# A change to a kernel

A Trainium2 kernel in raw Bass. Each change is traced through the code before it is run; then its result is given, and at the end why.

## The inputs

From the reference program:

~~~python
D_MODEL = 2048
BATCH = 1
SEQ = 512
DEPTH = 1
HEAD_DIM = 64
N_HEADS_A = 16
N_HEADS_B = 16
N_KV_B = 2
REP_B = N_HEADS_B // N_KV_B
D_A = N_HEADS_A * HEAD_DIM
D_B = N_HEADS_B * HEAD_DIM
D_KV_B = N_KV_B * HEAD_DIM
D_MIX = D_A + D_B
IN_COLS = 3 * D_A + D_B + 2 * D_KV_B
N_ALIBI = N_HEADS_A + N_HEADS_B
DILATED_CFG = ((128, 1), (512, 4), (2048, 16))
SWA_WINDOW = 128
BLK = 128
D_FF = -(-(8 * D_MODEL) // (3 * 256)) * 256
EPS = 1e-6
kernel_name = "hybrid_dilated_swa_sink_alibi"
_drawn_inputs = setup_inputs
def setup_inputs(seed: int = 0) -> dict:
    key = jax.random.key(seed)
    ks = jax.random.split(key, 12)
    f32 = jnp.float32
    x = jax.random.normal(ks[0], (BATCH, SEQ, D_MODEL), f32)
    attn_norm = 1.0 + 0.05 * jax.random.normal(ks[1], (DEPTH, D_MODEL), f32)
    w_in = jax.random.normal(ks[2], (DEPTH, D_MODEL, IN_COLS), f32) * D_MODEL ** -0.5
    sinks = 0.5 * jax.random.normal(ks[3], (DEPTH, N_HEADS_B), f32)
    out_norm_a = 1.0 + 0.05 * jax.random.normal(ks[4], (DEPTH, D_A), f32)
    out_norm_b = 1.0 + 0.05 * jax.random.normal(ks[5], (DEPTH, D_B), f32)
    w_out = jax.random.normal(ks[6], (DEPTH, D_MIX, D_MODEL), f32) * D_MIX ** -0.5
    ffn_norm = 1.0 + 0.05 * jax.random.normal(ks[7], (DEPTH, D_MODEL), f32)
    w_gate = jax.random.normal(ks[8], (DEPTH, D_MODEL, D_FF), f32) * D_MODEL ** -0.5
    w_up = jax.random.normal(ks[9], (DEPTH, D_MODEL, D_FF), f32) * D_MODEL ** -0.5
    w_down = jax.random.normal(ks[10], (DEPTH, D_FF, D_MODEL), f32) * D_FF ** -0.5
    final_norm = 1.0 + 0.05 * jax.random.normal(ks[11], (D_MODEL,), f32)
    return {"x": x, "attn_norm": attn_norm, "w_in": w_in, "sinks": sinks,
            "out_norm_a": out_norm_a, "out_norm_b": out_norm_b, "w_out": w_out,
            "ffn_norm": ffn_norm, "w_gate": w_gate, "w_up": w_up, "w_down": w_down,
            "final_norm": final_norm}
def setup_inputs(seed=0):
    import zlib
    import numpy as np
    out = dict(_drawn_inputs(seed))
    spreads = {}
    factors = {}
    for name, (base, spread) in spreads.items():
        noise = np.random.default_rng([zlib.crc32(name.encode()), seed]).standard_normal(out[name].shape)
        drawn = base * np.exp(spread * noise) if base else spread * noise
        out[name] = __import__('jax').numpy.asarray(drawn.astype(out[name].dtype))
    for name, factor in factors.items():
        out[name] = (out[name] * factor).astype(out[name].dtype)
    return out
~~~

## The kernel

This version passes the check below. Parts that the changes do not touch are left out, as marked.

~~~python
import numpy as np
import concourse.bass as bass
from concourse import mybir
from concourse.alu_op_type import AluOpType as ALU
ACT = mybir.ActivationFunctionType
AX_X = mybir.AxisListType.X
F32 = mybir.dt.float32
F32R = mybir.dt.float32r
BYTES = 4
P = 128
SEQ = 512
D = 2048
# ... lines 13 to 17 left out
FF = 5632
EPS = 1e-6
NT = SEQ // P
KD = D // P
NC = D // SEQ
# ... lines 23 to 31 left out
U_OUT = U_PAIR + 16 * PAIRS
U_DOWN = U_OUT + 64
TILES = FF // P
# ... lines 35 to 41 left out
DOUBLES = KD // 4
QUAD = 7
HALF = SEQ // 2
RING_T = 3
ALL_T = DOUBLES * TILES
FIRST = [(0, 0), (0, 1), (0, 2), (1, 0), (1, 1), (0, 3), (1, 2), (1, 3)]
LOOP_G = 6
BANK_Q, BANK_K, BANK_V = 0, 1, 4
BANK_S = (2, 3)
BANK_PT, BANK_O = 5, 7
BANK_G = (0, 4, 6, 1)
BANK_X = (2, 3, 5, 7)
BANK_SET = (BANK_G, BANK_X)
START_SPLITS = ([(0, 0), (0, 1)], [(0, 2)], [(0, 3), (1, 0)], [(1, 1)])
FIRST_SQ = 4 * (NC - 1)
LAST = [(t, n) for n in range(NC) for t in (0, 1)] + [(t, n) for t in (2, 3) for n in range(NC)]
# ... lines 58 to 63 stand in the diff
E_A = {b: (e, k0) for b, _, _, k0, _, e in S_A}
E_B = {b: (e, k0) for b, _, _, k0, _, e in S_B}
PT_A = [[(0, (0, 1, 2, 3), 0)], [(1, (1, 2, 3), 0), (3, (3,), 384)], [(2, (2, 3), 0)]]
PT_B = [[(0, (0, 1), 0), (1, (1, 2), 256)], [(2, (2, 3), 0), (3, (3,), 256)]]
ROUNDS = 10
HEAD = [("A", 0, 0), ("A", 1, 3), ("B", 0, 6), ("B", 1, 8)]
def build(nc, x, attn_norm, w_in, sinks, out_norm_a, out_norm_b, w_out, ffn_norm,
          w_gate, w_up, w_down, final_norm, c_dist, c_lnm, c_band, c_slope, c_ident, x_mid, gu_mid, out):
    spot = [(nc.sbuf_base + 63) // 64 * 64]
    def sb(name, shape, dt=F32, at=None):
        place = spot[0] if at is None else at
        size = int(np.prod(shape[1:])) * BYTES
        t = nc.alloc_sbuf_tensor_at(name, shape, dt, offset=place)
        if at is None:
            spot[0] = place + (size + 31) // 32 * 32
        assert place + size <= nc.sbuf_usable_end, name
        ends[name] = place + size
        return t
# ... lines 82 to 101 left out
    place_x = spot[0]
# ... lines 103 to 107 left out
    place_g = spot[0]
# ... lines 109 to 134 left out
    T_SIZE, RAW_SIZE, S_SIZE = 14336, 9216, 7168
    place_t1 = place_x + 8192
    place_raw1, place_raw0 = place_t1 + T_SIZE, place_t1 + T_SIZE + RAW_SIZE
    place_s = place_raw0 + RAW_SIZE
    place_act2 = place_att
    place_s4 = place_att + 16384
    place_t0 = place_s4 + 2 * T_SIZE
    place_ez = place_t0 + T_SIZE
    x_mix = [sb(f"x_mix{n}", [P, NT, SEQ], at=place_x + 8192 * ((n + 1) % NC)) for n in range(NC)]
    y_a = sb("y_a", [P, NT, D], at=place_y)
# ... lines 145 to 164 stand in the diff
    down_lo = sb("down_lo", [P, CHUNK, SEQ], F32R, at=place_s + 16384)
    x_res = sb("x_res", [P, NT, D], at=place_s + 32768)
    g_fin = sb("g_fin", [P, D], at=place_att)
    o_fin = sb("o_fin", [P, NC, SEQ], at=place_att + 8192)
    last_hi = sb("last_hi", [P, 12, SEQ], F32R, at=place_att + 16384)
    last_lo = sb("last_lo", [P, 12, SEQ], F32R, at=place_att + 40960)
    bank = [nc.alloc_psum_tensor(f"bank{i}", [P, 512], F32) for i in range(8)]
    def sem(name):
        return nc.alloc_semaphore(name)
    raw_loaded = [sem(f"raw_loaded{i}") for i in range(RING)]
    w_hi_done, w_lo_done, w_used = sem("w_hi_done"), sem("w_lo_done"), sem("w_used")
    x_loaded = [sem(f"x_loaded{i}") for i in range(2 * NC)]
    x_again = [sem(f"x_again{i}") for i in range(NC)]
    consts_loaded, ident_loaded, ones_done, gains_loaded = sem("consts_loaded"), sem("ident_loaded"), sem("ones_done"), sem("gains_loaded")
    xt_ready, xt_hi_done, xt_lo_done = sem("xt_ready"), sem("xt_hi_done"), sem("xt_lo_done")
    sq_done, sq_last_done, total_done, mean_done, inv_done = sem("sq_done"), sem("sq_last_done"), sem("total_done"), sem("mean_done"), sem("inv_done")
    wide_done, rbc_ready, rbc_done = sem("wide_done"), sem("rbc_ready"), sem("rbc_done")
    acc_taken, gains_turned, gains_done = sem("acc_taken"), sem("gains_turned"), sem("gains_done")
    qa_hi_done, qa_lo_done = sem("qa_hi_done"), sem("qa_lo_done")
    ka_hi_done, ka_lo_done = sem("ka_hi_done"), sem("ka_lo_done")
    qb_hi_done, qb_lo_done = sem("qb_hi_done"), sem("qb_lo_done")
    kb_hi_done, kb_lo_done = sem("kb_hi_done"), sem("kb_lo_done")
    vt_ready, va_hi_done, va_lo_done = sem("vt_ready"), sem("va_hi_done"), sem("va_lo_done")
    vbt_ready, vb_all_done = sem("vbt_ready"), sem("vb_all_done")
    vb_hi_done, vb_lo_done, zero_done = sem("vb_hi_done"), sem("vb_lo_done"), sem("zero_done")
    k_rest_zero = sem("k_rest_zero")
    s_ready, bias_done, low_done, sunk = sem("s_ready"), sem("bias_done"), sem("low_done"), sem("sunk")
    exp_done, sink_done, den_done, inv_den_done = sem("exp_done"), sem("sink_done"), sem("den_done"), sem("inv_den_done")
    p_ready, pt_ready, pt_hi_done, pt_lo_done = sem("p_ready"), sem("pt_ready"), sem("pt_hi_done"), sem("pt_lo_done")
    pv_done, o_low_done, o_sq_done, o_taken, sq_added = sem("pv_done"), sem("o_low_done"), sem("o_sq_done"), sem("o_taken"), sem("sq_added")
    ssq_ready, act_hi_done, act_lo_done = sem("ssq_ready"), sem("act_hi_done"), sem("act_lo_done")
    grp_ready, grp_taken, y_done = sem("grp_ready"), sem("grp_taken"), sem("y_done")
    gs_done, silu_done, act_done = sem("gs_done"), sem("silu_done"), sem("act_done")
    x_spilled = [sem(f"x_spilled{n}") for n in range(NC)]
    x_back = [sem(f"x_back{n}") for n in range(NC)]
# ... lines 200 to 207 stand in the diff
    scaled, stored = sem("scaled"), sem("stored")
    last_ready, gained, scaled_act = sem("last_ready"), sem("gained"), sem("scaled_act")
    w_in2, w_out2 = w_in[0], w_out[0]
    w_gate2, w_up2, w_down2 = w_gate[0], w_up[0], w_down[0]
    x2, out2 = x[0], out[0]
    gain_rows = probs[0]
    G_ATTN, G_FFN, G_OUT = 0, KD, 2 * KD
# ... lines 215 to 230 left out
    def with_bank(blocks, i):
        return max(j for j, b in enumerate(blocks) if b[1] == blocks[i][1]) + 1
    def wait_group(eng, group, t, last_unit):
        if t < NT - 1:
            eng.wait_ge(grp_ready, 3 * group + t + 1)
        else:
            eng.wait_ge(w_used, last_unit + 1)
    def place_of(i, j):
# ... lines 239 to 244 stand in the diff
        for dst, w in ((t_raw[r][:, 0:2, :, :], w_gate2), (t_raw[r][:, 7:9, :, :], w_up2)):
            yield (dst.rearrange("p j q c -> p (j q) c"),
                   w[512 * d:512 * (d + 1), bass.ds(g * P, P)].rearrange("(k p) c -> p k c", p=P))
    @block.sync
    def _(sp):
        def load(u4, s, src, first=False):
            if not first:
                sp.wait_ge(w_lo_done, 4 * u4 - 3 + s)
            dst = raw[:, s, :]
            if len(src.shape) == 3:
                dst = dst.rearrange("p (k c) -> p k c", c=P)
            sp.dma_start(dst, src).then_inc(raw_loaded[s], 16)
        def tall(w, j, col):
            return w[512 * j:512 * (j + 1), bass.ds(col, P)].rearrange("(k p) c -> p k c", p=P)
        sp.dma_start(ident[:, :], c_ident).then_inc(ident_loaded, 16)
        for n in range(2 * NC):
            cols = slice(256 * n, 256 * (n + 1))
            sp.dma_start(x_first[:, :, cols], x2[:, cols].rearrange("(t p) c -> p t c", p=P)).then_inc(x_loaded[n], 16)
# ... lines 263 to 270 left out
        with sp.Fori(0, 2) as g:
            for n in range(NC):
                for k in range(4):
                    load(U_OUT // 4 + 4 * g + n, k, w_out2[bass.ds(g * 512 + P * k, P), 512 * n:512 * (n + 1)])
        for n in range(NC):
            for k in range(8):
                load((U_OUT + 32 + 8 * n + k) // 4, k % 4, w_out2[D_A + P * k:D_A + P * (k + 1), 512 * n:512 * (n + 1)])
        def load_double(i, j):
            r = j % RING_T
            g, d = place_of(i, j)
            loads = list(double_loads(r, g, d))
# ... lines 282 to 291 stand in the diff
        for j in range(3, 8):
            load_double(0, j)
# ... lines 294 to 311 stand in the diff
            load_down(0, s)
        for k in (1, 2):
            sp.wait_ge(t_lo_done, ALL_T - 1)
            load_gu(0, k)
# ... lines 316 to 322 stand in the diff
                sp.wait_ge(t_used, ALL_T)
                load_gu(0, s + 1)
            if s in (8, 11, 18, 25):
                n = (8, 11, 18, 25).index(s)
# ... lines 327 to 338 stand in the diff
                if 8 <= s < 16:
                    load_gu(i + 1, s - 8)
        for s in range(32):
            load_down(CHUNKS - 1, s)
            if 8 <= s < 12:
                load_gu(CHUNKS, s - 8)
        for n in range(NC):
            for k in range(4):
                load(U_LAST // 4 + n, k, w_down2[FF - 512 + P * k:FF - 512 + P * (k + 1), 512 * n:512 * (n + 1)])
        for t in range(NT - 1):
            sp.wait_ge(scaled, t + 1)
            sp.dma_start(out2[P * t:P * (t + 1), :], x_res[:, t, :]).then_inc(stored, 16)
        sp.wait_ge(scaled, NT)
        sp.dma_start(out2[P * (NT - 1):SEQ, 0:D // 2], x_res[:, NT - 1, 0:D // 2]).then_inc(stored, 16)
        sp.wait_ge(stored, 16 * (NT + 1))
    @block.tensor
    def _(pe):
# ... lines 356 to 359 left out
        def turn_x(k):
# ... lines 361 to 363 left out
            for t in range(NT):
                mm = nc.tensor.transpose(b[:, P * t:P * (t + 1)], x_first[:, t, P * k:P * (k + 1)], ident[:, :])
            mm.then_inc(xt_ready, 1)
        def turn_mix(n):
            pe.wait_ge(grp_taken, 4 * (G_MIX + n) + 4)
            for q in range(NT):
                b = mix_bank(n, q)
                for t in range(NT):
                    mm = nc.tensor.transpose(b[:, P * t:P * (t + 1)], x_mix[n][:, t, P * q:P * (q + 1)], ident[:, :])
                mm.then_inc(xt_ready, 1)
        def spread_r(wide, count, b):
            pe.wait_ge(wide_done, count)
            for t in range(NT):
                mm = nc.tensor.matmul(bank[b][:, P * t:P * (t + 1)], wide[:, t, :], ident[:, :], start=True, stop=True)
            mm.then_inc(rbc_ready, 1)
        def tall_unit(u4, j, b, hh, hl):
            pe.wait_ge(w_lo_done, 4 * u4 + j + 1)
            for k in range(4):
                ws = slice(P * k, P * (k + 1))
                mm = three(bank[b][:, :], w_hi[:, j, ws], w_lo[:, j, ws], hh[:, 4 * j + k, :], hl[:, 4 * j + k, :],
# ... lines 384 to 390 left out
        def out_unit(g, s):
# ... lines 392 to 395 left out
            for t in range(NT):
# ... lines 397 to 400 left out
                mm = wide_products(t, bank[BANK_G[t]], act_hi[:, k, :], act_lo[:, k, :], k, k, k == 0, k == 3)
                if k == 3 and t < NT - 1:
                    mm.then_inc(grp_ready, 1)
            mm.then_inc(w_used, 1)
        def mix_unit(n, k):
# ... lines 406 to 409 left out
            for t in range(NT):
# ... lines 411 to 414 left out
                mm = wide_products(t, mix_bank(n, t), ah, al, k, k % 4, k == 0, k == 7)
                if k == 7 and t < NT - 1:
                    mm.then_inc(grp_ready, 1)
            mm.then_inc(w_used, 1)
        def double(j):
            r, (gj, d) = j % RING_T, place_of(0, j)
            pe.wait_ge(t_lo_done, j + 1)
            for q in range(2):
                sh, sl = s_hi[2 * d + q], s_lo[2 * d + q]
                for ti, si, which, h in PRODUCTS:
                    b = bank[BANK_SET[gj % 2][which]][:, HALF * h:HALF * (h + 1)]
# ... lines 426 to 431 stand in the diff
            pe.wait_ge(w_lo_done, U_DOWN + 32 * i + s + 1)
# ... lines 433 to 440 stand in the diff
                if k == 7 and t < NT - 1:
                    mm.then_inc(grp_ready, 1)
            mm.then_inc(w_used, 1)
        def scores(a, h, blocks):
            kind, odd, _ = HEAD[h]
            q, kh, kl = q_both[kind][odd], k_both[kind][odd], k_lo[kind][odd]
            for b, bk, c0, k0, keys, _ in blocks:
                qs, ks, s = slice(P * b, P * (b + 1)), slice(k0, k0 + keys), bank[bk][:, c0:c0 + keys]
                nc.tensor.matmul(s, q[:, qs], kh[:, ks], start=True, stop=False, skip_group_check=True)
                nc.tensor.matmul(s, q[:, qs], kl[:, ks], start=False, stop=True,
                                 skip_group_check=True).then_inc(s_ready, 1)
        def turn_p(a, h, r):
            kind, _, r0 = HEAD[h]
# ... lines 454 to 458 left out
            for kb, qbs, c0 in (PT_A if kind == "A" else PT_B)[r]:
                for n, qb in enumerate(qbs):
                    e, k0 = where[qb]
                    e += P * kb - k0
                    mm = nc.tensor.transpose(bank[BANK_PT][:, c0 + P * n:c0 + P * (n + 1)],
                                             probs[h % 2][:, e:e + P], ident[:, :])
            mm.then_inc(pt_ready, 1)
        def weigh_v(a, h, r):
# ... lines 467 to 472 left out
            for i, (kb, qbs, c0) in enumerate(rounds[r]):
# ... lines 474 to 477 left out
                mm = nc.tensor.matmul(o, v, pt_lo[:, buf, c0:c0 + n], start=False,
                                      stop=r == len(rounds) - 1 and i == len(rounds[r]) - 1, skip_group_check=True)
            mm.then_inc(pv_done, 1)
        def turn_v():
            for t in range(NT):
                mm = nc.tensor.transpose(bank[BANK_O][:, P * t:P * (t + 1)], proj[0][:, P * t:P * (t + 1)], ident[:, :])
            return mm
        def attend(s, a, kv):
            first = isinstance(a, int) and a == 0
# ... lines 487 to 599 left out
        for g in range(2):
            for s in range(16):
# ... lines 602 to 604 left out
                if g == 1 and s == 2:
                    pe.wait_ge(sq_added, 2 * PAIRS)
                    pe.wait_ge(pt_lo_done, ROUNDS * PAIRS)
                    for i, kind in enumerate("AB"):
                        for t in range(NT):
                            mm = nc.tensor.matmul(bank[BANK_PT][:, 4 * i + t:4 * i + t + 1],
                                                  sq_sum[kind][:, P * t:P * (t + 1)], ones[:, 0:1], start=True, stop=True)
                    mm.then_inc(ssq_ready, 1)
# ... lines 613 to 616 left out
                    turn_mix(n - 1)
        pe.wait_ge(s_raw_done, 30)
        for j in range(ALL_T):
            g, d = place_of(0, j)
            if g < 2:
# ... lines 622 to 637 stand in the diff
            for s in range(32):
                down_unit(i, s)
        for m, (t, n) in enumerate(LAST):
            if m % 2 and m < 8:
                continue
            todo = [(m, t), (m + 1, t + 1)] if m < 8 else [(m, t)]
            for k in range(4):
# ... lines 645 to 648 left out
                for mi, ti in todo:
# ... lines 650 to 655 left out
                    mm = three(b[:, :], down_hi[:, k, ts], down_lo[:, k, ts], wh, wl, k == 0, k == 3)
                    if k == 3:
                        mm.then_inc(last_ready, 1)
    @block.scalar
    def _(act):
        def split(u4, s, wait_slot=True):
            act.wait_ge(raw_loaded[s], 16 * (u4 + 1))
            if wait_slot:
                act.wait_ge(w_used, 4 * u4 + s - 3)
            nc.scalar.activation(w_hi[:, s, :], raw[:, s, :], ACT.Copy).then_inc(w_hi_done, 1)
# ... lines 666 to 701 left out
        def pt_high(a, h, r):
            kind, _, r0 = HEAD[h]
# ... lines 704 to 803 left out
        for dst, src in ((dist, c_dist), (lnm, c_lnm), (band, c_band), (slope, c_slope), (sink, sinks[0, :].partition_broadcast(P))):
# ... lines 805 to 819 left out
        def act_high(g, k):
# ... lines 821 to 823 left out
            dst = act_hi if g < 3 else act2_hi
            nc.scalar.activation(dst[:, k, :], o_t[:, 4 * g + k, :], ACT.Copy,
                                 scale=gains[:, G_OUT + 4 * g + k:G_OUT + 4 * g + k + 1]).then_inc(act_hi_done, 1)
        def s_high(j):
            act.wait_ge(s_sum_done, 3 * (j + 1))
            nc.scalar.activation(s_hi[j][:, :, :].rearrange("p a c -> p (a c)"),
                                 s_raws[j == 5][:, 2:9, :].rearrange("p a c -> p (a c)"), ACT.Copy).then_inc(s_hi_done, 1)
        def s_gained(j):
            n, q = j // 2, j % 2
            k = 4 * n + q
            act.wait_ge(xt_ready, KD + k + 3)
            if j == 5:
                act.wait_ge(x_spilled[0], 16)
                act.wait_ge(x_spilled[1], 16)
# ... lines 838 to 841 left out
            for slot, b, half, g in ((8, top, 0, g0), (7, top, 1, g0), (1, low, 0, g1), (0, low, 1, g1),
                                     (2, low, 1, neg_gain[:, k + 2:k + 3])):
                nc.scalar.activation(s_raws[j == 5][:, slot, :], b[:, HALF * half:HALF * (half + 1)], ACT.Copy, scale=g).then_inc(s_raw_done, 1)
        def spill_mix(n):
            act.wait_ge(grp_taken, 4 * (G_MIX + n) + 4)
            act.dma_start(x_mid[:, 512 * n:512 * (n + 1)].rearrange("(t p) c -> p t c", p=P), x_mix[n][:, :, :]).then_inc(x_spilled[n], 16)
        def t_high(i, j):
            r = j % RING_T
            act.wait_ge(t_sum_done, 2 * (24 * i + j) + 2)
            if not (isinstance(i, int) and i == 0 and j < RING_T):
# ... lines 852 to 864 stand in the diff
        for k in range(4):
            act_high(0, k)
        for g in range(2):
            for s in range(16):
                split(*ahead(U_OUT // 4 + 4 * g + s // 4, s % 4))
                if g == 0:
                    if s == 1:
                        for n in range(NC):
# ... lines 873 to 884 left out
        for n in range(NC):
            for k in range(8):
# ... lines 887 to 903 left out
                if n == 3 and k == 3:
# ... lines 905 to 909 left out
                    for r in range(2):
                        for dst, src in double_loads(r, 0, r):
                            act.dma_start(dst, src).then_inc(t_loaded[r], 16)
# ... lines 913 to 917 left out
        act.wait_ge(w_used, U_DOWN)
# ... lines 919 to 925 left out
        x_square(x_mix[NC - 1], NC - 1, junk[:, :], FIRST_SQ)
        for j in range(5, 8):
            t_high(0, j)
        def six_groups(i):
            for j in range(8, 32):
# ... lines 931 to 943 stand in the diff
        def silu(i, k):
            act.wait_ge(gs_done, 8 * i + k + 1)
            nc.scalar.activation(gu_s[k][:, 0, :], gu_s[k][:, 0, :], ACT.Silu).then_inc(silu_done, 1)
        def down_high(i, k):
            act.wait_ge(act_done, 8 * i + k + 1)
            if isinstance(i, int) and i == 0:
                act.wait_ge(t_used, ALL_T - 2)
            else:
                act.wait_ge(w_used, U_DOWN + 32 * (i - 1) + 24 + k + 1)
            nc.scalar.activation(down_hi[:, k, :], gu_s[k][:, 0, :], ACT.Copy).then_inc(act_hi_done, 1)
        def ahead_down(i, s):
            split(U_DOWN // 4 + 8 * i + (s + AHEAD) // 4, (s + AHEAD) % 4)
        def down(i, next_tiles):
            first = isinstance(i, int) and i == 0
            for s in range(32):
                ahead_down(i, s)
                if s == 0 and not first:
                    down_high(i, CHUNK - 1)
                if first and s + 2 < CHUNK:
# ... lines 963 to 970 stand in the diff
                    down_high(i + 1, s - 25)
                if first and s == 10:
# ... lines 973 to 986 stand in the diff
        down(CHUNKS - 1, 4)
        def squares_of(m0, count):
            for m in range(m0, m0 + count):
# ... lines 990 to 996 stand in the diff
        for j in range(4, 16):
            act.wait_ge(raw_loaded[j % 4], 16 * (U_LAST // 4 + j // 4 + 1))
            nc.scalar.activation(last_hi[:, j - 4, :], raw[:, j % 4, :], ACT.Copy).then_inc(w_hi_done, 1)
            if j in (9, 13):
# ... lines 1001 to 1004 left out
        act.wait_ge(gained, NC)
# ... lines 1006 to 1008 left out
        act.dma_start(out2[P * (NT - 1):SEQ, D // 2:D], x_res[:, NT - 1, D // 2:D]).then_inc(stored, 16)
    @block.vector
    def _(dve):
        def split(u4, s):
            dve.wait_ge(w_hi_done, 4 * u4 + s + 1)
            nc.vector.tensor_tensor(w_lo[:, s, :], raw[:, s, :], w_hi[:, s, :].bitcast(F32), ALU.subtract).then_inc(w_lo_done, 1)
# ... lines 1015 to 1039 left out
        def set_bias(a, h):
            kind, odd, _ = HEAD[h]
# ... lines 1042 to 1069 left out
        def pt_low(a, h, r):
            kind, _, r0 = HEAD[h]
# ... lines 1072 to 1209 left out
        def act_low(g, k):
            dst, hi = (act_lo, act_hi) if g < 3 else (act2_lo, act2_hi)
# ... lines 1212 to 1228 left out
        def add_a(n):
# ... lines 1230 to 1232 left out
            for t in range(NT):
                xt = x_mix[n][:, t, :]
                nc.vector.scalar_tensor_tensor(xt, y_a[:, t, 512 * n:512 * (n + 1)], inv[:, t:t + 1], xt,
                                               ALU.mult, ALU.add).then_inc(y_done, 1)
        def s_sums(j):
            dve.wait_ge(s_raw_done, 5 * (j + 1))
            nc.vector.tensor_tensor(s_raws[j == 5][:, 3:5, :], s_raws[j == 5][:, 1:9:7, :], s_raws[j == 5][:, 0:1, :].broadcast_to([P, 2, HALF]), ALU.add).then_inc(s_sum_done, 1)
            nc.vector.tensor_tensor(s_raws[j == 5][:, 5:7, :], s_raws[j == 5][:, 7:9, :], s_raws[j == 5][:, 0:2, :], ALU.subtract).then_inc(s_sum_done, 1)
            dve.wait_ge(s_sum_done, 3 * j + 2)
            nc.vector.scalar_tensor_tensor(s_raws[j == 5][:, 7, :], s_raws[j == 5][:, 8, :], -1.0, s_raws[j == 5][:, 7, :], ALU.mult, ALU.subtract).then_inc(s_sum_done, 1)
        def s_low(j):
            dve.wait_ge(s_hi_done, j + 1)
            nc.vector.tensor_tensor(s_lo[j][:, :, :], s_raws[j == 5][:, 2:9, :], s_hi[j][:, :, :].bitcast(F32), ALU.subtract).then_inc(s_lo_done, 1)
        def t_sums(i, j):
            r = j % RING_T
            x = t_raw[r][:, :, :, :].rearrange("p a q c -> p a (q c)")
            dve.wait_ge(t_loaded[r], 32 * (8 * i + j // RING_T + 1))
            nc.vector.tensor_tensor(x[:, 2:6, :].rearrange("p (a b) c -> p a b c", b=2),
                                    x[:, 0:9:8, :].unsqueeze(2).broadcast_to([P, 2, 2, HALF]),
                                    x[:, 1:8:6, :].unsqueeze(1).broadcast_to([P, 2, 2, HALF]), ALU.add).then_inc(t_sum_done, 1)
            nc.vector.tensor_tensor(x[:, 6, :], x[:, 7, :], x[:, 1, :], ALU.subtract).then_inc(t_sum_done, 1)
        def t_low(i, j):
            r = j % RING_T
            dve.wait_ge(t_hi_done, 24 * i + j + 1)
# ... lines 1257 to 1277 stand in the diff
            for s in range(16):
                split(*ahead(U_OUT // 4 + 4 * g + s // 4, s % 4))
                if g == 0:
                    if s == 0:
# ... lines 1282 to 1289 left out
                if g == 1 and s == 3:
                    dve.wait_ge(ssq_ready, 1)
                    nc.vector.tensor_scalar(mean[:, :], bank[BANK_PT][:, 0:8], 1.0 / D_A, EPS, ALU.mult, ALU.add).then_inc(mean_done, 1)
# ... lines 1293 to 1341 left out
                t_low(0, j - 1)
        def six_groups(i):
            for j in range(8, 32):
                t_sums(i, j)
# ... lines 1346 to 1356 stand in the diff
                    dve.wait_ge(inv_done, 3)
# ... lines 1358 to 1370 stand in the diff
        def gate_times_up(i, k):
            dve.wait_ge(silu_done, 8 * i + k + 1)
            nc.vector.tensor_tensor(gu_s[k][:, 0, :], gu_s[k][:, 0, :], gu_s[k][:, 1, :], ALU.mult).then_inc(act_done, 1)
        def down_low(i, k):
            low_half(down_lo[:, k, :], gu_s[k][:, 0, :], down_hi[:, k, :], act_hi_done, 16 + 8 * i + k + 1, act_lo_done)
        def ahead_down(i, s):
            split(U_DOWN // 4 + 8 * i + (s + AHEAD) // 4, (s + AHEAD) % 4)
        def add_down(i, n, t):
# ... lines 1379 to 1381 left out
            wait_group(dve, G_DOWN + 4 * i + n, t, U_DOWN + 32 * i + 8 * n + 7)
            nc.vector.scalar_tensor_tensor(x_res[:, t, cols], mix_bank(n, t)[:, :], r2_sign[:, t:t + 1], x_res[:, t, cols],
                                           ALU.mult, ALU.add).then_inc(grp_taken, 1)
        def down(i, next_tiles):
            first = isinstance(i, int) and i == 0
            for s in range(32):
                ahead_down(i, s)
                if s == 0 and not first:
                    down_low(i, CHUNK - 1)
                if first and s + 4 < CHUNK:
                    gate_scaled(0, s + 4)
                if first and s + 3 < CHUNK:
                    gate_times_up(0, s + 3)
# ... lines 1395 to 1402 stand in the diff
                            add_down(i, s // 8 - 1, t)
                        elif not first:
                            add_down(i - 1, NC - 1, t)
                if 12 <= s < 12 + next_tiles:
                    gate_scaled(i + 1, s - 12)
                if 14 <= s < 14 + next_tiles:
# ... lines 1409 to 1426 stand in the diff
        down(CHUNKS - 1, 4)
        split(U_LAST // 4, AHEAD)
        for t in range(NT):
            add_down(CHUNKS - 1, NC - 1, t)
        dve.wait_ge(gfin_loaded, 16)
        def add_last(m):
            t, n = LAST[m]
            cols = slice(512 * n, 512 * (n + 1))
            dve.wait_ge(last_ready, m + 1)
            nc.vector.scalar_tensor_tensor(x_res[:, t, cols], bank[LAST_BANK[m % 8]][:, :], r2_sign[:, t:t + 1], x_res[:, t, cols],
                                           ALU.mult, ALU.add).then_inc(grp_taken, 1)
            if t == NT - 1:
                dve.wait_ge(grp_taken, TAKEN_DOWN + m + 1)
                nc.vector.tensor_tensor(o_fin[:, n, :], x_res[:, t, cols], g_fin[:, cols], ALU.mult).then_inc(gained, 1)
        def finish_mean(t, squares_done):
            dve.wait_ge(sq_done, FIRST_SQ + 16 + squares_done)
            nc.vector.tensor_reduce(total[:, t:t + 1], sums[:, t, :], AX_X, ALU.add).then_inc(total_done, 1)
            dve.wait_ge(total_done, 3 + t)
            nc.vector.tensor_scalar(mean[:, t:t + 1], total[:, t:t + 1], 1.0 / D, EPS, ALU.mult, ALU.add).then_inc(mean_done, 1)
# ... lines 1446 to 1478 left out
    def _(pool):
        def invert(count, cols):
            pool.wait_ge(mean_done, count)
            nc.gpsimd.tensor_tensor(inv[:, cols], mean[:, cols], half[:, cols], ALU.pow).then_inc(inv_done, 1)
# ... lines 1483 to 1488 left out
        def add_squares(a, j):
            s = sq_sum["AB"[j]][:, :]
            pool.wait_ge(o_sq_done, 2 * a + j + 1)
            nc.gpsimd.tensor_tensor(s, s, squares[:, :], ALU.add).then_inc(sq_added, 1)
# ... lines 1493 to 1505 left out
        pool.wait_ge(zero_done, 2)
        invert(1, slice(0, NT))
        attend(0)
        with pool.Fori(1, PAIRS) as a:
# ... lines 1510 to 1516 stand in the diff
def constants():
    i = np.arange(P)[:, None]
    d = i + (SEQ - P) - np.arange(SEQ)[None, :]
    times = (d >= 0) * ((d <= 128) * 1 + (d % 4 == 0) + (d % 16 == 0))
# ... lines 1521 to 1531 left out
def kernel(**inputs):
# ... lines 1533 to 1538 left out
    for name, a in given.items():
        arrays[f"in_{name}"] = a
        args[name] = nc.dram_tensor(f"in_{name}", a.shape, mybir.dt.from_np(a.dtype), kind="ExternalInput").ap()
    args["x_mid"] = nc.dram_tensor("x_mid", (SEQ, D), F32, kind="Internal").ap()
    args["gu_mid"] = nc.dram_tensor("gu_mid", (TILES, P, 2 * SEQ), F32, kind="Internal").ap()
    args["out"] = nc.dram_tensor("out_x", (1, SEQ, D), F32, kind="ExternalOutput").ap()
# ... lines 1545 to 1547 left out
~~~

## The check

Each version is built for the chip and then run in the instruction-level simulator with its race detector on. The run must end, and the outputs must be finite and agree with the reference within bounds. A version can fail by a data race, a semaphore race, a deadlock, NaN or inf, wrong values, a read of memory that it has not written, or a refusal by the build. The simulator fills memory that was never written with NaN and refuses most reads of bytes that still belong to an earlier tile.

## Change 1, to the kernel above

~~~diff
--- before.py
+++ after.py
@@ -58,6 +58,10 @@
 LAST_BANK = (0, 4, 6, 1, 2, 3, 5, 7)
 PRODUCTS = [(1, 6, 0, 0), (4, 0, 0, 1), (0, 4, 1, 0), (6, 3, 1, 1), (2, 5, 2, 0), (3, 1, 2, 1), (5, 2, 3, 0)]
 BOTH, CROSS, OTHER, SPREAD = 0, 1, 2, 3
+SEVEN = [(0, 4, 4), (6, 3, 5), (5, 2, 6), (2, 5, 1), (3, 1, 2), (1, 6, 0), (4, 0, 3)]
+SEVEN_BANK = (0, 4, 6, 1, 2, 3, 5)
+POSTS = 5
+BANK_R2 = 7
 SPREAD_T = 27
 S_A = [(3, 2, 0, 0, 512, 768), (2, 3, 0, 0, 384, 384), (0, 3, 384, 0, 128, 0), (1, 2, 0, 0, 256, 128)]
 S_B = [(0, 2, 0, 0, 128, 0), (1, 2, 128, 0, 256, 128), (2, 3, 0, 128, 256, 384), (3, 3, 256, 256, 256, 640)]
@@ -145,20 +149,22 @@
     act2_hi = sb("act2_hi", [P, 4, SEQ], F32R, at=place_act2)
     act2_lo = sb("act2_lo", [P, 4, SEQ], F32R, at=place_act2 + 8192)
     places_s = [place_s + T_SIZE * j for j in range(4)] + [place_s4, place_s4 + T_SIZE, place_g, place_act2]
-    s_hi = [sb(f"s_hi{j}", [P, QUAD, HALF], F32R, at=places_s[j]) for j in range(KD // 2)]
-    s_lo = [sb(f"s_lo{j}", [P, QUAD, HALF], F32R, at=places_s[j] + S_SIZE) for j in range(KD // 2)]
+    s_two = [sb(f"s_two{j}", [P, 2, QUAD, HALF], F32R, at=places_s[j]) for j in range(KD // 2)]
+    s_hi = [s_two[j][:, 0, :, :] for j in range(KD // 2)]
+    s_lo = [s_two[j][:, 1, :, :] for j in range(KD // 2)]
     s_raws = [sb(f"s_raw{i}", [P, 9, HALF], at=at) for i, at in enumerate((place_ez, place_t1))]
     places_r = [place_raw0, place_raw1, place_w]
     places_t = [place_t0, place_t1, place_w + RAW_SIZE]
     t_raw = [sb(f"t_raw{r}", [P, 9, 2, P], at=places_r[r]) for r in range(RING_T)]
     t_hi = [sb(f"t_hi{r}", [P, QUAD, 2, P], F32R, at=places_t[r]) for r in range(RING_T)]
     t_lo = [sb(f"t_lo{r}", [P, QUAD, 2, P], F32R, at=places_t[r] + S_SIZE) for r in range(RING_T)]
-    gu_out = [sb(f"gu_out{r}", [P, 4, HALF], at=place_ez + 4096 * r) for r in range(2)]
-    crossed = sb("crossed", [P, 3, HALF], at=place_ez + 8192)
+    part = sb("part", [P, QUAD, HALF], at=place_ez)
+    part_low = sb("part_low", [P, QUAD, HALF], at=place_x)
     junk = sb("junk", [P, SEQ], at=place_ez + 9216)
-    r2_bc = sb("r2_bc", [P, SEQ], at=place_x)
-    r2_wide = sb("r2_wide", [P, NT, P], at=place_x + 6144)
-    places_u = [place_x + 2048, place_raw0, place_raw0 + 4096, place_raw1, place_raw1 + 4096,
+    junk_last = sb("junk_last", [P, SEQ], at=place_ez)
+    r2_bc = sb("r2_bc", [P, SEQ], at=place_g + 14336)
+    r2_wide = sb("r2_wide", [P, NT, P], at=place_ez + 7168)
+    places_u = [place_ez + 7168, place_raw0, place_raw0 + 4096, place_raw1, place_raw1 + 4096,
                 place_t1, place_t1 + 4096, place_t1 + 8192]
     gu_s = [sb(f"gu_s{k}", [P, 2, SEQ], at=places_u[k]) for k in range(CHUNK)]
     down_hi = sb("down_hi", [P, CHUNK, SEQ], F32R, at=place_s)
@@ -200,8 +206,8 @@
     s_raw_done, s_sum_done, s_hi_done, s_lo_done = sem("s_raw_done"), sem("s_sum_done"), sem("s_hi_done"), sem("s_lo_done")
     t_loaded = [sem(f"t_loaded{r}") for r in range(RING_T)]
     t_sum_done, t_hi_done, t_lo_done, t_used = sem("t_sum_done"), sem("t_hi_done"), sem("t_lo_done"), sem("t_used")
-    crossed_done, post_done = sem("crossed_done"), sem("post_done")
-    gu_stored = [sem(f"gu_stored{r}") for r in range(2)]
+    prod_ready, bank_taken, folded, post_done = sem("prod_ready"), sem("bank_taken"), sem("folded"), sem("post_done")
+    gu_stored = sem("gu_stored")
     gu_loaded = [sem(f"gu_loaded{k}") for k in range(CHUNK)]
     neg_gain_done, sign_done = sem("neg_gain_done"), sem("sign_done")
     neg_done, gfin_loaded = sem("neg_done"), sem("gfin_loaded")
@@ -239,6 +245,9 @@
         return FIRST[j] if isinstance(i, int) and i == 0 and j < 8 else (LOOP_G * i + j // DOUBLES, j % DOUBLES)
     def used_by(i, gj):
         return (6, 8)[gj] if isinstance(i, int) and i == 0 and gj < 2 else 4 * (LOOP_G * i + gj) + 4
+    def taken_by(i, gj):
+        g = LOOP_G * i + gj
+        return 4 * (g + 1) if isinstance(g, int) and g < 2 else 14 * g - 6
     def half_banks(gj, which):
         return bank[BANK_SET[gj % 2][which]][:, :].rearrange("p (a c) -> p a c", c=HALF)
     def double_loads(r, g, d):
@@ -282,10 +291,6 @@
             sp.wait_ge(t_lo_done, 24 * i + j - 2)
             for dst, src in loads:
                 sp.dma_start(dst, src).then_inc(t_loaded[r], 16)
-        def store_gu(i, gj):
-            dst = gu_mid[bass.ds(LOOP_G * i + gj, 1), :, :].rearrange("o p c -> p (o c)")
-            sp.wait_ge(post_done, 4 * (LOOP_G * i + gj) + 4)
-            sp.dma_start(dst, gu_out[gj % 2][:, :, :].rearrange("p a c -> p (a c)")).then_inc(gu_stored[gj % 2], 16)
         sp.wait_ge(w_lo_done, U_DOWN)
         for dst, src in double_loads(2, 0, 2):
             sp.dma_start(dst, src).then_inc(t_loaded[2], 16)
@@ -294,18 +299,17 @@
         with sp.Fori(0, 7) as i:
             for j in range(8, 32):
                 load_double(i, j)
-                if j % 4 == 2:
-                    store_gu(i, j // 4 - 2)
         def load_gu(i, k):
             src = gu_mid[bass.ds(8 * i + k, 1), :, :].rearrange("o p c -> p (o c)")
             if isinstance(i, int) and i < 2:
-                sp.wait_ge(gu_stored[k % 2], 16 * (4 * i + k // 2 + 1))
+                sp.wait_ge(gu_stored, 16 * (8 * i + k + 1))
             if not (isinstance(i, int) and i == 0):
                 sp.wait_ge(act_lo_done, 16 + 8 * (i - 1) + k + 1)
             sp.dma_start(gu_s[k][:, :, :].rearrange("p a c -> p (a c)"), src).then_inc(gu_loaded[k], 16)
         def load_down(i, s):
             n, k = s // 8, s % 8
             load(U_DOWN // 4 + 8 * i + s // 4, s % 4, w_down2[bass.ds(i * 1024 + P * k, P), 512 * n:512 * (n + 1)])
+        sp.wait_ge(rbc_ready, 2)
         load_gu(0, 0)
         sp.wait_ge(t_lo_done, ALL_T - 2)
         for s in range(4):
@@ -316,7 +320,6 @@
         for k in (3, 4):
             sp.wait_ge(t_lo_done, ALL_T)
             load_gu(0, k)
-        store_gu(7, 0)
         for s in range(4, 32):
             load_down(0, s)
             if 4 <= s < 7:
@@ -327,12 +330,9 @@
                 sp.wait_ge(x_spilled[n], 16)
                 sp.dma_start(x_res[:, :, 512 * n:512 * (n + 1)],
                              x_mid[:, 512 * n:512 * (n + 1)].rearrange("(t p) c -> p t c", p=P)).then_inc(x_back[n], 16)
-            if s == 15:
-                store_gu(7, 1)
             if 16 <= s < 24:
                 load_gu(1, s - 16)
-        for r in range(2):
-            sp.wait_ge(gu_stored[r], 16 * TILES // 2)
+        sp.wait_ge(gu_stored, 16 * TILES)
         with sp.Fori(1, CHUNKS - 1) as i:
             for s in range(32):
                 load_down(i, s)
@@ -426,6 +426,24 @@
                     mm = three(b, t_hi[r][:, ti, q, :], t_lo[r][:, ti, q, :], sh[:, si, :], sl[:, si, :],
                                d == 0 and q == 0 and h == 0, d == DOUBLES - 1 and q == 1)
             mm.then_inc(t_used, 1)
+        def double_wide(j):
+            r, (g, d) = j % RING_T, (j // DOUBLES, j % DOUBLES)
+            pe.wait_ge(t_lo_done, j + 1)
+            for i, (ti, si, _) in enumerate(SEVEN):
+                b = bank[SEVEN_BANK[i]]
+                if d == 0 and g == 2:
+                    pe.wait_ge(bank_taken, 4 if i < 4 else i + 1)
+                elif d == 0:
+                    pe.wait_ge(bank_taken, taken_by(0, g - 2) + 2 * (i + 1))
+                for q in range(2):
+                    both = s_two[2 * d + q][:, :, si, :]
+                    nc.tensor.matmul(b[:, :].rearrange("p (a c) -> p a c", c=HALF), t_hi[r][:, ti, q, :], both,
+                                     start=d == 0 and q == 0, stop=False, skip_group_check=True)
+                    mm = nc.tensor.matmul(b[:, 0:HALF], t_lo[r][:, ti, q, :], both[:, 0, :], start=False,
+                                          stop=d == DOUBLES - 1 and q == 1, skip_group_check=True)
+                if d == DOUBLES - 1 and i < QUAD - 1:
+                    mm.then_inc(prod_ready, 1)
+            mm.then_inc(t_used, 1)
         def down_unit(i, s):
             n, k = s // 8, s % 8
             group = G_DOWN + 4 * i + n
@@ -433,8 +451,10 @@
             if n == 0:
                 pe.wait_ge(act_lo_done, 16 + 8 * i + k + 1)
             for t in range(NT):
-                if k == 0 and isinstance(i, int) and i == 0 and n < 2:
-                    pe.wait_ge(post_done, 4 * (TILES - 1 + n))
+                if k == 0 and isinstance(i, int) and i == 0 and n == 0:
+                    pe.wait_ge(bank_taken, taken_by(0, TILES - 2) + 2 * (t + 1))
+                elif k == 0 and isinstance(i, int) and i == 0 and n == 1:
+                    pe.wait_ge(bank_taken, taken_by(0, TILES - 1))
                 elif k == 0:
                     pe.wait_ge(grp_taken, 4 * group + t - 7)
                 mm = wide_products(t, mix_bank(n, t), down_hi[:, k, :], down_lo[:, k, :], k, k % 4, k == 0, k == 7)
@@ -622,16 +642,15 @@
                 pe.wait_ge(s_lo_done, 2 * d + 2)
             if g == 1 and d == 0:
                 pe.wait_ge(s_raw_done, 40)
-            if g >= 2 and d == 0:
-                pe.wait_ge(post_done, 4 * (g - 1))
-            if j == SPREAD_T + 1:
-                pe.wait_ge(rbc_done, 2)
-            double(j)
+            if g < 2:
+                double(j)
+            else:
+                double_wide(j)
             if j == 0:
                 turn_mix(NC - 1)
             if j == SPREAD_T:
-                pe.wait_ge(post_done, 4 * g)
-                spread_r(r2_wide, 2, BANK_SET[(g + 1) % 2][SPREAD])
+                pe.wait_ge(bank_taken, 8)
+                spread_r(r2_wide, 2, BANK_R2)
         for s in range(32):
             down_unit(0, s)
         with pe.Fori(1, CHUNKS) as i:
@@ -852,13 +871,41 @@
                 act.wait_ge(t_used, 24 * i + j - 2)
             nc.scalar.activation(t_hi[r][:, :, :, :].rearrange("p a q c -> p (a q c)"),
                                  t_raw[r][:, 1:8, :, :].rearrange("p a q c -> p (a q c)"), ACT.Copy).then_inc(t_hi_done, 1)
-        def cross(i, gj):
-            b = half_banks(gj, CROSS)
-            act.wait_ge(t_used, used_by(i, gj))
-            if not (isinstance(i, int) and i == 0 and gj == 0):
-                act.wait_ge(post_done, 4 * (LOOP_G * i + gj) - 2)
-            nc.scalar.activation(crossed[:, 0:2, :], b, ACT.Copy).then_inc(crossed_done, 1)
-            nc.scalar.activation(crossed[:, 2, :], b[:, 0, :], ACT.Copy).then_inc(crossed_done, 1)
+        def slots_free(i, gj, stored_too):
+            g = LOOP_G * i + gj
+            act.wait_ge(post_done, POSTS * g)
+            if stored_too:
+                act.wait_ge(gu_stored, 16 * g)
+        def take_halves(gj):
+            act.wait_ge(t_used, used_by(0, gj))
+            if gj == 0:
+                act.wait_ge(s_sum_done, 3 * 8)
+            else:
+                slots_free(0, gj, True)
+            for which, slots in ((BOTH, slice(0, 4, 3)), (CROSS, slice(4, 6)), (OTHER, slice(1, 3)), (SPREAD, slice(6, 7))):
+                b = half_banks(gj, which)
+                if which == SPREAD:
+                    b = b[:, 0:1, :]
+                nc.scalar.activation(part[:, slots, :], b, ACT.Copy).then_inc(bank_taken, 1)
+        def take_products(i, gj, i0=0, i1=QUAD):
+            g = LOOP_G * i + gj
+            for p in range(i0, i1):
+                b, slot = bank[SEVEN_BANK[p]], SEVEN[p][2]
+                if p == 0:
+                    slots_free(i, gj, False)
+                    if isinstance(g, int) and g == 2:
+                        act.wait_ge(x_spilled[NC - 1], 16)
+                        act.wait_ge(sq_done, FIRST_SQ + 16)
+                    else:
+                        act.wait_ge(folded, 16 * (g - 2))
+                if p == 3:
+                    slots_free(i, gj, True)
+                if p < QUAD - 1:
+                    act.wait_ge(prod_ready, (QUAD - 1) * (g - 2) + p + 1)
+                else:
+                    act.wait_ge(t_used, used_by(i, gj))
+                nc.scalar.activation(part_low[:, slot, :], b[:, HALF:2 * HALF], ACT.Copy).then_inc(bank_taken, 1)
+                nc.scalar.activation(part[:, slot, :], b[:, 0:HALF], ACT.Copy).then_inc(bank_taken, 1)
         act.wait_ge(kb_lo_done, 4)
         act.wait_ge(vb_lo_done, 4)
         act.wait_ge(neg_gain_done, 1)
@@ -931,13 +978,14 @@
                 first = isinstance(i, int) and i == 0
                 if first and j == SPREAD_T + 3:
                     act.wait_ge(rbc_ready, 2)
-                    nc.scalar.activation(r2_bc[:, :], half_banks(SPREAD_T // 4 + 1, SPREAD).rearrange("p a c -> p (a c)"),
-                                         ACT.Copy).then_inc(rbc_done, 1)
+                    nc.scalar.activation(r2_bc[:, :], bank[BANK_R2][:, :], ACT.Copy).then_inc(rbc_done, 1)
+                if j % 4 == 2 and not (first and j == 10):
+                    take_products(i, j // 4 - 1)
                 t_high(i, j)
                 if first and j == 8:
-                    cross(0, 0)
-                if j % 4 == 2:
-                    cross(i, j // 4 - 1)
+                    take_halves(0)
+                if first and j == 10:
+                    take_halves(1)
         six_groups(0)
         with act.Fori(1, 7) as i:
             six_groups(i)
@@ -963,8 +1011,6 @@
                     down_high(0, s + 2)
                 if first and s + 4 < CHUNK:
                     silu(0, s + 4)
-                if first and s == 6:
-                    cross(7, 1)
                 if 13 <= s < 13 + next_tiles:
                     silu(i + 1, s - 13)
                 if 25 <= s < 25 + next_tiles:
@@ -973,14 +1019,16 @@
                     act.dma_start(g_fin[:, :], final_norm.partition_broadcast(P)).then_inc(gfin_loaded, 16)
         act.wait_ge(t_used, ALL_T - 2)
         silu(0, 0)
-        silu(0, 1)
         split(U_DOWN // 4, 0)
         down_high(0, 0)
+        split(U_DOWN // 4, 1)
+        split(U_DOWN // 4, 2)
+        take_products(7, 1, 0, 5)
+        silu(0, 1)
+        take_products(7, 1, 5, QUAD)
+        down_high(0, 1)
         silu(0, 2)
-        split(U_DOWN // 4, 1)
-        down_high(0, 1)
         silu(0, 3)
-        split(U_DOWN // 4, 2)
         down(0, CHUNK)
         with act.Fori(1, CHUNKS - 1) as i:
             down(i, CHUNK)
@@ -990,7 +1038,7 @@
                 t, n = LAST[m]
                 act.wait_ge(grp_taken, TAKEN_DOWN + m + 1)
                 act.wait_ge(sq_done, FIRST_SQ + 16 + m)
-                nc.scalar.activation(junk[:, :], x_res[:, t, 512 * n:512 * (n + 1)], ACT.Square,
+                nc.scalar.activation(junk_last[:, :], x_res[:, t, 512 * n:512 * (n + 1)], ACT.Square,
                                      accum_out=sums[:, t, n:n + 1]).then_inc(sq_done, 1)
         split(U_LAST // 4, AHEAD)
         done = 0
@@ -1257,21 +1305,19 @@
             nc.vector.tensor_tensor(t_lo[r][:, :, :, :].rearrange("p a q c -> p (a q c)"),
                                     t_raw[r][:, 1:8, :, :].rearrange("p a q c -> p (a q c)"),
                                     t_hi[r][:, :, :, :].rearrange("p a q c -> p (a q c)").bitcast(F32), ALU.subtract).then_inc(t_lo_done, 1)
-        def post_first(i, gj):
-            g, z, b = LOOP_G * i + gj, gu_out[gj % 2], half_banks(gj, BOTH)
-            dve.wait_ge(t_used, used_by(i, gj))
-            dve.wait_ge(crossed_done, 2 * g + 2)
-            if not (isinstance(i, int) and i == 0 and gj < 2):
-                dve.wait_ge(gu_stored[gj % 2], 16 * (3 * i + gj // 2))
-            nc.vector.tensor_tensor(z[:, 0:4:3, :], b, crossed[:, 0:2, :], ALU.subtract).then_inc(post_done, 1)
-            nc.vector.tensor_tensor(z[:, 1:3, :], b, crossed[:, 1:3, :], ALU.add).then_inc(post_done, 1)
-        def post_second(i, gj):
-            g, z = LOOP_G * i + gj, gu_out[gj % 2]
-            dve.wait_ge(post_done, 4 * g + 2)
-            nc.vector.tensor_tensor(z[:, 1:3, :], half_banks(gj, OTHER), z[:, 1:3, :], ALU.add).then_inc(post_done, 1)
-            dve.wait_ge(post_done, 4 * g + 3)
-            nc.vector.tensor_tensor(z[:, 1:3, :], half_banks(gj, SPREAD)[:, 0:1, :].broadcast_to([P, 2, HALF]), z[:, 1:3, :],
-                                    ALU.add).then_inc(post_done, 1)
+        def post(i, gj):
+            g = LOOP_G * i + gj
+            if isinstance(g, int) and g < 2:
+                dve.wait_ge(bank_taken, taken_by(i, gj))
+            else:
+                dve.wait_ge(folded, 16 * (g - 1))
+            nc.vector.tensor_tensor(part[:, 1, :], part[:, 1, :], part[:, 5, :], ALU.add).then_inc(post_done, 1)
+            nc.vector.tensor_tensor(part[:, 2, :], part[:, 2, :], part[:, 4, :], ALU.add).then_inc(post_done, 1)
+            dve.wait_ge(post_done, POSTS * g + 2)
+            nc.vector.tensor_tensor(part[:, 1:3, :], part[:, 1:3, :], part[:, 0:4:3, :], ALU.add).then_inc(post_done, 1)
+            dve.wait_ge(post_done, POSTS * g + 3)
+            nc.vector.tensor_tensor(part[:, 1:3, :], part[:, 1:3, :], part[:, 6:7, :].broadcast_to([P, 2, HALF]), ALU.add).then_inc(post_done, 1)
+            nc.vector.tensor_tensor(part[:, 0:4:3, :], part[:, 0:4:3, :], part[:, 4:6, :], ALU.subtract).then_inc(post_done, 1)
         for k in range(4):
             act_low(0, k)
         for g in range(2):
@@ -1346,11 +1392,9 @@
                 t_low(i, j - 1)
                 first = isinstance(i, int) and i == 0
                 if first and j == 8:
-                    post_first(0, 0)
-                if j % 4 == 0:
-                    post_second(i, j // 4 - 2)
+                    post(0, 0)
                 if j % 4 == 3:
-                    post_first(i, j // 4 - 1)
+                    post(i, j // 4 - 1)
                 if first and j == 14:
                     row_means(2)
                 if first and j == 17:
@@ -1358,13 +1402,11 @@
                     nc.vector.tensor_copy(r2_sign[:, 0:2], inv[:, 0:2]).then_inc(sign_done, 1)
                     nc.vector.tensor_scalar(r2_sign[:, 2:4], inv[:, 2:4], -1.0, None, ALU.mult).then_inc(sign_done, 1)
                     dve.wait_ge(sign_done, 2)
-                    dve.wait_ge(x_spilled[NC - 1], 16)
                     widen_r(r2_wide, r2_sign)
         six_groups(0)
         with dve.Fori(1, 7) as i:
             six_groups(i)
         t_low(7, 7)
-        post_second(7, 0)
         def gate_scaled(i, k):
             dve.wait_ge(gu_loaded[k], 16 * (i + 1))
             nc.vector.tensor_tensor(gu_s[k][:, 0, :], gu_s[k][:, 0, :], r2_bc[:, :], ALU.mult).then_inc(gs_done, 1)
@@ -1395,8 +1437,7 @@
                 if first and s + 2 < CHUNK:
                     down_low(0, s + 2)
                 if first and s == 6:
-                    post_first(7, 1)
-                    post_second(7, 1)
+                    post(7, 1)
                 if s % 8 < 2:
                     for t in (2 * (s % 8), 2 * (s % 8) + 1):
                         if s >= 8:
@@ -1409,18 +1450,18 @@
                     gate_times_up(i + 1, s - 14)
                 if 25 <= s < 25 + next_tiles:
                     down_low(i + 1, s - 25)
-        for k in range(2):
-            gate_scaled(0, k)
+        gate_scaled(0, 0)
         gate_times_up(0, 0)
         split(U_DOWN // 4, 0)
         down_low(0, 0)
+        split(U_DOWN // 4, 1)
+        split(U_DOWN // 4, 2)
+        gate_scaled(0, 1)
+        gate_times_up(0, 1)
         gate_scaled(0, 2)
-        gate_times_up(0, 1)
-        split(U_DOWN // 4, 1)
+        gate_scaled(0, 3)
         down_low(0, 1)
-        gate_scaled(0, 3)
         gate_times_up(0, 2)
-        split(U_DOWN // 4, 2)
         down(0, CHUNK)
         with dve.Fori(1, CHUNKS - 1) as i:
             down(i, CHUNK)
@@ -1510,7 +1551,19 @@
             attend(a)
         add_squares(PAIRS - 1, 1)
         invert(2, slice(0, 2 * NT))
-        invert(3, slice(0, NT))
+        def store_gu(g):
+            pool.wait_ge(post_done, POSTS * (g + 1))
+            nc.gpsimd.dma_start(gu_mid[g, :, :], part[:, 0:4, :].rearrange("p a c -> p (a c)")).then_inc(gu_stored, 16)
+        def fold(g):
+            pool.wait_ge(bank_taken, taken_by(0, g))
+            nc.gpsimd.dma_start(part[:, :, :].rearrange("p a c -> p (a c)"), part_low[:, :, :].rearrange("p a c -> p (a c)"),
+                                accum_op=ALU.add).then_inc(folded, 16)
+        for g in range(TILES):
+            if g >= 2:
+                fold(g)
+            store_gu(g)
+            if g == 1:
+                invert(3, slice(0, NT))
         for t in range(NT):
             invert(4 + t, slice(t, t + 1))
     block.__exit__(None, None, None)
~~~

### Trace

1. The hunks, in diff order.
- Constants: `SEVEN` (t piece, s piece, slot), `SEVEN_BANK` = 0,4,6,1,2,3,5, `POSTS` = 5, `BANK_R2` = 7.
- Layout: `s_two` joins `s_hi`/`s_lo`. `part` goes at `place_ez` and `part_low` at `place_x`. `junk_last`, `r2_bc`, `r2_wide` and `gu_s[0]` get new places.
- Semaphores: `prod_ready`, `bank_taken`, `folded` and a single `gu_stored`. Helper: `taken_by`.
- sync: `store_gu` leaves, and the gu waits change.
- tensor: `double_wide` for g >= 2, new bank waits in `down_unit`, spread into bank 7.
- scalar: `take_halves` and `take_products` replace `cross`; the tail is reordered.
- vector: `post` replaces `post_first`/`post_second`; the tail is reordered.
- gpsimd: accumulating `fold` DMAs, stores, and a moved `invert(3, ...)`.

2. Arithmetic. Are the seven slots right? `PRODUCTS` has (1,6) and (4,0) as BOTH, and they go to slots 0 and 3. CROSS (0,4), (6,3) goes to 4, 5. OTHER (2,5), (3,1) goes to 1, 2. SPREAD (5,2) goes to 6. `take_halves` uses the same slots: `slice(0, 4, 3)`, 4:6, 1:3, 6:7.
`post` forms p1 = other0 + cross1 + both0 + spread and p2 = other1 + cross0 + both1 + spread. It then forms p0 = both0 - cross0 and p3 = both1 - cross1. The removed code gave the same four. The in-place dependencies carry waits on `POSTS * g + 2` and `+ 3`; the last subtract writes slots 0 and 3, which no later post of its group reads.

3. `double_wide`. The moving operand is [P,2,256], 512 columns, and the output is one 2 KiB bank. hi·hi lands in columns 0:256 and hi·lo in 256:512; lo·hi is added to 0:256. `start` is set only at d=0, q=0, and that matmul covers the whole bank. The Trainium skill's PSUM page says the first flagged matmul clears its bank and later ones add where bits are set, so the eight wide matmuls and eight narrow ones add up. The upper half goes to `part_low`, and `fold` adds it to `part`.

4. Bank counts. `take_halves` increments `bank_taken` by 4 per group, giving 4 and 8. Each later group adds 14, and `taken_by(0,2)` = 22 = 8 + 14.
- g=2: banks 0,4,6,1 wait for 4. Banks 2,3,5 wait for 5,6,7, which are group 1's BOTH, CROSS and OTHER reads of exactly those banks.
- g=3: product i waits for 8 + 2(i+1), after both reads of that bank.
- g=43: it starts from `taken_by(0,41)` = 568, so 570 to 582.
- `down_unit`: n=0 waits for 582 + 2(t+1), matching G banks 0,4,6,1. n=1 waits for 596.
Bank 7 is last taken at count 8, which is what the spread waits for. ScalarE's read of it at j=30 precedes later `bank_taken` increments in a strict FIFO. Dropping the `rbc_done` wait leaves no open bank collision.

5. Product signals. Six `prod_ready` increments come per group, the last on a bank's final lo·hi matmul. ScalarE waits for 6(g-2)+p+1; the seventh bank waits on `t_used` 4g+4. For g=7 (i=1, j=10), p=0 needs 31, the first increment after five groups, and p=6 needs `t_used` 32. For g=42 (i=6, j=30) they are 241 and 172. The group indices run 2..6 for i=0, then 6i+1..6i+6, and finally 43, so none is skipped.

6. Can ScalarE overwrite `part` or `part_low` early? Slots 4,5,6 are written at p=0..2 after `post_done` 5g. The store reads only slots 0:4. From p=3, `gu_stored` 16g covers that store. `part_low` waits on `folded` 16(g-2), exactly the folds of groups 2..g-1. The accumulate waits for `taken_by(0, g)`, and DVE waits for `folded` 16(g-1) before touching `part`. The DMA page warns that an accumulate loses other writes in between; here no access of `part` is open during it.

7. Semaphore sharing between DMAs. The Trainium skill's DMA page warns that two DMAs in flight on one semaphore make a partial count ambiguous. Store g+1 needs post g+1, which needs ScalarE's slots past p=3, which needs `gu_stored` 16(g+1). For group 1, `take_halves(1)` waits for 16. Fold g+1 needs p=0 of that group, hence post g, hence fold g. One transfer per semaphore is open at a time, so no wait can be met by mixed increments. The final count is 704 = 16·44, as sync waits.

8. Places. `part` takes 7·256·4 = 7168 bytes. `r2_wide` is at `place_ez + 7168` and ends at 9216; `gu_s[0]` runs 7168 to 11264, where `junk` also ended. `s_raws[0]` ends at 9216, and its reads must be over before `part` is written: `take_halves(0)` waits for `t_used` 6, whose sixth double waited for `s_lo_done` 8, and `s_sum_done` 24 covers the sums.
`gu_s[0]` is loaded after `rbc_ready` 2, behind the PE's read of `r2_wide` and the means that follow the `junk` squares. `part_low` lies inside `x_mix[3]` (`place_x`, 8192 bytes). Its first write waits for `x_spilled[3]`, `sq_done` 28 and `prod_ready` 1, and the last follows `turn_mix(NC - 1)` on the PE.

9. `r2_bc` at `place_g + 14336` follows the 14336 bytes of `s_two[6]`. Could `x_res` reach it? `place_s` is `place_x + 40960`, so `s_two[0..3]` end at +98304 and `x_res` at +106496. `s_two[6]` coexists with them, so with `place_g` above them `r2_bc` starts at +112640 or later. What else is allocated just past it stands in left-out lines. DVE's first read follows many later `t_hi_done` waits on ScalarE.

10. First trips for a cycle. ScalarE j=8 takes group 0 once `t_used` is 6; DVE j=8 runs `t_low(0,7)` and then `post(0,0)`. Pool stores. ScalarE j=10 takes group 1 after `t_used` 8, which needs only `t_lo_done` 8. PE double 8 then gets counts 5 to 7, and `t_high(0,11)` gets `t_used` 9. DVE j=11 posts group 1. Pool then waits for mean 3, produced at DVE j=14 before the j=15 post needs fold 2, and `inv_done` 3 is there for j=17. No cycle.

11. Middle trip. ScalarE takes a group at j%4=2 before `t_high(j)`, needing the previous post, which DVE does at the earlier j%4=3. That post needs `t_low` only up to j-4. It closes.

12. Tail. DVE finishes `t_low(7, 7)`, so the PE can end all doubles. ScalarE waits for `t_used` 174, which frees `s_two[0..2]` under `down_hi`/`down_lo` and ring slot 2 (last double 173) under the weight splits. `take_products(7, 1, 0, 5)` needs `post_done` 215, already made at i=6, j=31. DVE's `gate_times_up(0, 1)` waits for `silu(0, 1)`, which follows that take. `down_high(0, 1)` gets `act_done` 2 from it. `silu(0, 2)` and `(0, 3)` find `gs_done` 3 and 4, since DVE scales both before `down_low(0, 1)`. `post(7, 1)` at s=6 needs `folded` 672, reachable from count 596. `gs_done`, `silu_done` and `act_done` keep order 0,1,2,3.

13. Legality. Pool touches no PSUM: `fold` and `store_gu` are SBUF or DRAM. The accumulate is issued from GpSimd, fp32 to fp32, each element named once. `junk_last` over `part` is written after the `gu_stored` 704 wait, via `gu_loaded`, the gate and ScalarE's own waits.

14. Weighing. The riskiest new access is the accumulating DMA into `part` between ScalarE's writes and DVE's posts; it is closed by `pool.wait_ge(bank_taken, taken_by(0, g))` and `dve.wait_ge(folded, 16 * (g - 1))`. The remaining doubt is the unseen neighbour of `r2_bc`. The printed lines show no fault, so a pass is forecast.

Verdict before the run: it passes the check (chance of passing: 83 in 100).

### Result

The version failed with a data race.

~~~text
RaceCondition: Single-core race (core 0)
WRITE(last_lo_152) without proper synchronization with prior op WRITE(junk_last_135) which is Activation instruction #1721, but this WRITE is only synchronized with Activation instructions through #1720.
Prior Instruction I-13779 : ACT Activation wait:S[sq_done]>=30 out=[dt.float32@junk_last_135_set:[[512, 128], [1, 512]], dt.float32@sums_57_set+1:[[16, 128], [1, 1]]] in=[dt.float32@x_res_148_set+512:[[8192, 128], [1, 512]], 0, 1, 0] func=ActivationFunctionType.Square  update:S[sq_done]++1
Current Instruction I-16578 : DVE TensorTensor wait:S[w_hi_done]>=374 out=[dt.float32r@last_lo_152_set+4608:[[6144, 128], [1, 512]]] in=[dt.float32@raw_63_set+512:[[2048, 128], [1, 512]], dt.float32@last_hi_151_set+4608:[[6144, 128], [1, 512]]] op=AluOpType.subtract  update:S[w_lo_done]++1
~~~

## Trying a fix

The prior write is ScalarE's Square into `junk_last`, with `sq_done` at 30, hence m=2. The current write is DVE's into `last_lo` element 4608, slot 9, which waits for `w_hi_done` 374. `place_ez` is `place_att` + 16384 + 3·14336 = +59392. `last_lo` starts at +40960, so slot 9 starts at +40960 + 18432 = +59392, exactly where the change put `junk_last`. The j=13 high copy increments before the squares that likely follow it, so its count does not cover Square #1721. A wait alone would be wrong: later squares could overwrite weights that the PE still needs. The scratch needs bytes outside `last_lo`, which ends at +65536. `place_ez + 9216` is +68608, the old `junk` place. Only the moved `gu_s[0]` newly shares it, and that tile is dead by then.

~~~diff
--- before.py
+++ after.py
@@ -162,5 +162,5 @@
     part_low = sb("part_low", [P, QUAD, HALF], at=place_x)
     junk = sb("junk", [P, SEQ], at=place_ez + 9216)
-    junk_last = sb("junk_last", [P, SEQ], at=place_ez)
+    junk_last = sb("junk_last", [P, SEQ], at=place_ez + 9216)
     r2_bc = sb("r2_bc", [P, SEQ], at=place_g + 14336)
     r2_wide = sb("r2_wide", [P, NT, P], at=place_ez + 7168)
~~~

The scratch now covers `place_att` + 68608 to 70656, clear of `last_lo`, and no allocation grows. The new risk is its overlap with `gu_s[0]`. DVE's last `down_low` read of that tile precedes `add_last(0)`, whose `grp_taken` count every final square awaits; ScalarE's own reads are earlier too. The final squares used these bytes before the change. A second fault in the remaining tail is possible but less likely. Chance of passing: 88 in 100.

The patched version passed the check.

The run confirms that `junk_last` at `place_ez + 9216` passes; the patched version was not run on a chip. The patch cures the overlap and adds no wait. It gives up only the new place for this buffer, which now has the same bytes as `junk`. Which of the final squares follow the j=13 high copy rests on left-out lines; that the reported one, #1721, does follows from the message, since the wait for `w_hi_done` 374 covers ScalarE only through #1720.

## Why change 1 failed

The rule is from the message: a write to bytes that another engine wrote must be ordered after that earlier write, by a wait or a chain of waits that covers it. Before the change the squares went to `junk`, clear of `last_lo`, so no such wait was needed.

A chip could give wrong numbers. The Trainium skill's overview calls unsynchronised concurrent access to the same memory a real hazard. Squares landing on row 9 after DVE's write would likely enter the n = 3 down products as low halves (not run).

The trace in hindsight. Step 13 stopped short. It says "`junk_last` over `part` is written after the `gu_stored` 704 wait", so it compared the new buffer only with `part` and did not ask what else lies at `place_ez` in the last phase. Step 8 visited `place_ez` but tested only `s_raws[0]`, `part`, `r2_wide`, `gu_s[0]` and `junk`.

Step 14 ranked the accumulating DMA as the riskiest access and kept a doubt about the neighbour of `r2_bc`. Its sentence "The printed lines show no fault" is false, because the overlap of `junk_last` and `last_lo` follows from printed placements alone. The patched version keeps the accumulating DMA and the place of `r2_bc` unchanged, and passes. The counts in steps 4, 5, 7 and 12 hold on recount.

To carry over. When a change moves a scratch buffer to another base, reduce that base to bytes from a common origin and compare the buffer with every tensor alive in the phase that writes it, not only with the tensor newly placed at the same name.
